# A change to a kernel

A Trainium2 kernel in Tile for eight cores. Each change is traced through the code before it is run; then its result is given, and at the end why.

## The inputs

From the reference program:

~~~python
D_MODEL = 1024
BATCH = 1
SEQ = 1024
DEPTH = 1
GRID_W = 64
CTX_LEN = 256
MIX_WIDTH = D_MODEL
FOURIER_HEAD_DIM = 64
FOURIER_WIDTH = MIX_WIDTH // 4
FOURIER_HEADS = FOURIER_WIDTH // FOURIER_HEAD_DIM
SSD_WIDTH = MIX_WIDTH - FOURIER_WIDTH
SSD_HEAD_DIM = 64
SSD_HEADS = SSD_WIDTH // SSD_HEAD_DIM
SSD_GROUPS = 4
SSD_STATE = 128
GROUP_STATE = SSD_GROUPS * SSD_STATE
CONV_WIDTH = 3
CHUNK = 128
D_FF = 2816
N_MOD = 9
MACARON_WEIGHT = 0.5
EPS = 1e-6
CONV_DIM = GROUP_STATE + SSD_WIDTH + GROUP_STATE
PROJ_WIDTH = FOURIER_WIDTH + SSD_WIDTH + CONV_DIM + 2 * SSD_HEADS
kernel_name = 'hybrid_fourier_ssd_dit_layer'
_drawn_inputs = setup_float32
def setup_float32(seed: int = 0) -> dict:
    key = jax.random.key(0)
    ks = iter(jax.random.split(key, 32))
    f32 = jnp.float32
    L = DEPTH
    def normal(shape, scale=1.0):
        return scale * jax.random.normal(next(ks), shape, f32)
    def gain(shape):
        return 1.0 + 0.1 * jax.random.normal(next(ks), shape, f32)
    d = {}
    d['x'] = normal((BATCH, SEQ, D_MODEL))
    d['c'] = normal((BATCH, D_MODEL))
    d['ctx'] = normal((BATCH, CTX_LEN, D_MODEL))
    d['c_ctx'] = normal((D_MODEL,))
    d['ada_w'] = normal((L, D_MODEL, N_MOD * D_MODEL), D_MODEL ** -0.5)
    d['ada_b'] = normal((L, N_MOD * D_MODEL), 0.02)
    d['ffn1_norm_pre'] = gain((L, D_MODEL))
    d['ffn1_norm_post'] = gain((L, D_MODEL))
    d['ffn1_w_gate'] = normal((L, D_MODEL, D_FF), D_MODEL ** -0.5)
    d['ffn1_w_up'] = normal((L, D_MODEL, D_FF), D_MODEL ** -0.5)
    d['ffn1_w_down'] = normal((L, D_FF, D_MODEL), D_FF ** -0.5)
    d['mix_norm_pre'] = gain((L, D_MODEL))
    d['mix_norm_post'] = gain((L, D_MODEL))
    d['w_in'] = normal((L, D_MODEL, PROJ_WIDTH), D_MODEL ** -0.5)
    d['fourier_w'] = normal((L, FOURIER_HEADS, FOURIER_HEAD_DIM, FOURIER_HEAD_DIM), FOURIER_HEAD_DIM ** -0.5)
    d['conv_w'] = normal((L, CONV_WIDTH, CONV_DIM), CONV_WIDTH ** -0.5)
    d['conv_b'] = normal((L, CONV_DIM), 0.02)
    dt_init = jnp.exp(jax.random.uniform(next(ks), (L, 2, SSD_HEADS), f32, math.log(1e-3), math.log(1e-1)))
    d['dt_bias'] = dt_init + jnp.log(-jnp.expm1(-dt_init))
    d['a_log'] = jnp.log(jax.random.uniform(next(ks), (L, 2, SSD_HEADS), f32, 1.0, 16.0))
    d['d_skip'] = gain((L, SSD_HEADS))
    d['ssd_norm'] = gain((L, SSD_WIDTH))
    d['w_out'] = normal((L, MIX_WIDTH, D_MODEL), MIX_WIDTH ** -0.5)
    d['ffn2_norm_pre'] = gain((L, D_MODEL))
    d['ffn2_norm_post'] = gain((L, D_MODEL))
    d['ffn2_w_gate'] = normal((L, D_MODEL, D_FF), D_MODEL ** -0.5)
    d['ffn2_w_up'] = normal((L, D_MODEL, D_FF), D_MODEL ** -0.5)
    d['ffn2_w_down'] = normal((L, D_FF, D_MODEL), D_FF ** -0.5)
    return d
def setup_float32(seed=0):
    import zlib
    import numpy as np
    out = dict(_drawn_inputs(seed))
    spreads = {}
    factors = {'ctx': 4.456, 'c_ctx': 2.676, 'conv_b': 5.161, 'd_skip': 4.935}
    for name, (base, spread) in spreads.items():
        noise = np.random.default_rng([zlib.crc32(name.encode()), seed]).standard_normal(out[name].shape)
        drawn = base * np.exp(spread * noise) if base else spread * noise
        out[name] = jnp.asarray(drawn.astype(out[name].dtype))
    for name, factor in factors.items():
        out[name] = (out[name] * factor).astype(out[name].dtype)
    return out
def setup_inputs():
    return {k: jnp.asarray(v).astype(jnp.bfloat16) for k, v in setup_float32(0).items()}
~~~

## The kernel

This version passes the check below. Parts that the changes do not touch are left out, as marked.

~~~python
import contextlib
import numpy as np
import ml_dtypes
import concourse.bass as bass
from concourse import mybir
BF = mybir.dt.bfloat16
F32 = mybir.dt.float32
ACT = mybir.ActivationFunctionType
ALU = mybir.AluOpType
G8 = [list(range(8))]
ORD = {mybir.EngineType.PE, mybir.EngineType.Activation, mybir.EngineType.DVE, mybir.EngineType.SP}
NX = 130
NCX = 34
NT = NX + NCX
EPS = 1e-6
RING = 20
NEG = -1.0e9
def input_shard_spec():
    r8 = ("core_a", "core_b", "hbm")
    return {"ada_w": (None, r8, None), "c": (None, r8), "c_ctx": (r8,)}
def _consts():
    i = np.arange(128)
    t, l = i[:, None], i[None, :]
    eye = np.eye(128)
    u = (t <= l) * 1.0
    lo = (t >= l) * 1.0
    us = (t < l) * 1.0
    ls = (t > l) * 1.0
    mf = np.where(t > l, NEG, 0.0)
    mb = np.where(t < l, NEG, 0.0)
    ang = 2 * np.pi * np.outer(np.arange(64), np.arange(64)) / 64.0
    c2 = np.kron(np.eye(2), np.cos(ang)) / 256.0
    s2 = np.kron(np.eye(2), -np.sin(ang)) / 256.0
    shared = np.concatenate([eye, u, lo, us, ls, -u, -lo, mf, mb, c2, s2], axis=1)
    percore = np.zeros((8, 128, 2048 + 4 + 36 + 64 + 4), np.float32)
    scan = np.zeros((8, 16, 192), np.float32)
    k8 = np.arange(8)
    for r in range(8):
        j = np.arange(1024)[:, None]
        ll = r * 128 + np.arange(128)[None, :]
        a = 2 * np.pi * ((j * ll) % 1024) / 1024.0
        tab = np.stack([np.cos(a), np.sin(a)], axis=1)
        tab = tab.reshape(8, 128, 2, 128).transpose(1, 0, 2, 3).reshape(128, 2048)
        percore[r, :, :2048] = tab
        percore[r, :, 2048:2052] = [1.0 * (r > 0), 1.0 * (r < 7), 1.0 * (r > 0), 1.0 * (r < 7)]
        sel = np.zeros((128, 36))
        if r > 0:
            sel[32 + 2 * (r - 1) + 1, 0] = 1
            sel[48 + 2 * (r - 1) + 1, 2] = 1
        if r < 7:
            sel[32 + 2 * (r + 1), 1] = 1
            sel[48 + 2 * (r + 1), 35] = 1
        for q in range(32):
            sel[q, 3 + q] = 1
        percore[r, :, 2052:2088] = sel
        fwd = r < 4
        gt = (k8[:, None] > k8[None, :]) * 1.0
        lt = (k8[:, None] < k8[None, :]) * 1.0
        after, before = (gt, lt) if fwd else (lt, gt)
        ax = np.concatenate([np.repeat(after, 8, axis=1), np.ones((8, 64))], axis=1)
        ac = np.concatenate([np.zeros((8, 64)), np.repeat(after, 8, axis=1)], axis=1)
        bx = np.repeat(before, 8, axis=1)
        scan[r, 0::2] = np.concatenate([ax, bx], axis=1)
        scan[r, 1::2] = np.concatenate([ac, np.ones((8, 64))], axis=1)
        m = np.full((2, 8, 8, 8, 8), NEG)
        for mm in range(8):
            m[1, :, mm, :, mm] = 0.0
            for jj in range(8):
                src = range(jj) if fwd else range(jj + 1, 8)
                for ii in src:
                    m[0, ii, mm, jj, mm] = 0.0
        percore[r, :, 2088:2152] = m.reshape(128, 64)
        percore[r, 96:, 2152] = 1
        percore[r, 0, 2153] = 1
        percore[r, 1, 2154] = 1
    return shared.astype(ml_dtypes.bfloat16), percore.astype(ml_dtypes.bfloat16), scan.astype(np.float32)
def kernel(tc, ins, outs):
    nc = tc.nc
    out = outs[0]
    sh_np, pc_np, sc_np = _consts()
    d_sh = nc.inline_tensor(sh_np, name="shconst")
    d_pc = nc.inline_tensor(pc_np, name="pcconst")
    d_sc = nc.inline_tensor(sc_np, name="scconst")
    pid = nc.sync.partition_id()
    vpid = nc.vector.partition_id()
    with (
        contextlib.ExitStack() as es,
        tc.sbuf_pool(name="const", bufs=1) as cp,
        tc.sbuf_pool(name="wg", bufs=1) as wpool,
        tc.sbuf_pool(name="act", bufs=1) as ap_,
        tc.psum_pool(name="ps", bufs=1) as pp,
    ):
        _ms = es.enter_context(tc.manual_schedule(engines=ORD))
        def sb(shape, dt, name, bufs=1, tag=None):
            return ap_.tile(shape, dt, name=name, tag=tag or name, bufs=bufs)
        def ps(shape, name, dt=F32, tag=None, bufs=2):
            return pp.tile(shape, dt, name=name, tag=tag or name, bufs=bufs)
        rows = lambda ap: ap.rearrange("(r p) -> r p", p=128)
        cvec = cp.tile([128, 2], BF, name="cvec")
        nc.sync.dma_start(out=cvec[:, 0:1], in_=ins["c"][0].rearrange("(p o) -> p o", o=1))
        nc.scalar.dma_start(out=cvec[:, 1:2], in_=ins["c_ctx"][:].rearrange("(p o) -> p o", o=1))
        awx = sb([128, 6144], BF, "awx", tag="bigA")
        awb = sb([128, 3072], BF, "awb", tag="bigB")
        nc.sync.dma_start(out=awx[:, 0:2048], in_=ins["ada_w"][0][:, 0:2048])
        sh = cp.tile([128, 11 * 128], BF, name="sh")
        nc.scalar.dma_start(out=sh[:, 0:128], in_=d_sh[:, 0:128])
        IDN, U, L, US, LS, NU, NL, MF, MB, C2, S2 = (sh[:, i * 128:(i + 1) * 128] for i in range(11))
        xr = sb([128, 1024], BF, "xr", tag="cat")
        nc.sync.dma_start(out=xr[:], in_=ins["x"][0, bass.ds(pid * 128, 128), :])
        xc = sb([64, 1024], BF, "xc", tag="orow")
        nc.sync.dma_start(out=xc[0:32, :], in_=ins["ctx"][0, bass.ds(pid * 32, 32), :])
        nc.scalar.dma_start(out=xc[32:48, :], in_=ins["x"][0].rearrange("(c r) d -> c r d", r=128)[:, 0:128:127, :])
        nc.scalar.dma_start(out=xc[48:64, :], in_=ins["ctx"][0].rearrange("(c r) d -> c r d", r=32)[:, 0:32:31, :])
        v1 = cp.tile([80, 128], BF, name="v1")
        nc.scalar.dma_start(out=v1[0:72, :], in_=rows(ins["ada_b"][0]))
        nc.scalar.dma_start(out=v1[72:80, :], in_=rows(ins["ffn1_norm_pre"][0]))
        pc = cp.tile([128, 2156], BF, name="pc")
        nc.sync.dma_start(out=pc[:, 2048:2156], in_=d_pc[bass.ds(pid, 1), :, 2048:2156].rearrange("o p f -> p (o f)"))
        CT = pc[:, 0:2048].rearrange("p (i s l) -> p i s l", i=8, s=2)
        HM = pc[:, 2048:2052]
        SEL = pc[0:64, 2052:2088]
        SMASK = pc[:, 2088:2152]
        CMASK, E0, E1 = pc[:, 2152:2153], pc[0:2, 2153:2154], pc[0:2, 2154:2155]
        v3 = cp.tile([40, 128], BF, name="v3")
        v2 = cp.tile([48, 128], BF, name="v2")
        rowv = cp.tile([128, 1852], BF, name="rowv")
        nc.gpsimd.memset(rowv[:], 0.0)
        scn = cp.tile([16, 192], F32, name="scn")
        fw = cp.tile([128, 2, 128], BF, name="fw")
        nc.gpsimd.memset(fw[:], 0.0)
        def ada_load(t0, nt):
            dst = awb[:] if t0 == 16 else awx[:, 2048:6144]
            nc.sync.dma_start(out=dst, in_=ins["ada_w"][0][:, t0 * 128:(t0 + nt) * 128])
        late = []
        def small(o, i):
            late.append(lambda: nc.sync.dma_start(out=o, in_=i))
        for j, n in enumerate(["ffn1_norm_post", "mix_norm_pre", "mix_norm_post", "ffn2_norm_pre", "ffn2_norm_post"]):
            small(v3[8 * j:8 * j + 8, :], rows(ins[n][0]))
        small(v2[0:42, :], ins["conv_w"][0].rearrange("k (t p) -> (k t) p", p=128))
        small(v2[42:48, :], rows(ins["ssd_norm"][0]))
        small(rowv[0:1, 0:1792], ins["conv_b"][0:1, :])
        small(rowv[0:1, 1792:1816], ins["dt_bias"][0:1].rearrange("o a b -> o (a b)"))
        small(rowv[0:1, 1816:1840], ins["a_log"][0:1].rearrange("o a b -> o (a b)"))
        small(rowv[0:1, 1840:1852], ins["d_skip"][0:1, :])
        small(scn[:], d_sc[bass.ds(pid, 1), :, :].rearrange("o p f -> p (o f)"))
        for pr in range(2):
            for hh in range(2):
                small(fw[64 * hh:64 * hh + 64, pr, 64 * hh:64 * hh + 64], ins["fourier_w"][0, 2 * pr + hh])
        chain = []
        DEP = mybir.DependencyInfo(mybir.DependencyClass.Sync, mybir.DependencyReason.DATA)
        gate = []
        def stream(out_, in_, depth):
            ins_ = nc.sync.dma_start(out=out_, in_=in_)
            ins_ = getattr(ins_, "ins", ins_)
            if gate:
                tc.add_manual_dep(ins_, gate.pop(), DEP)
            if depth and len(chain) >= depth:
                tc.add_manual_dep(ins_, chain[-depth].name, DEP)
            chain.append(ins_)
        def load_cols(w, c0, width, depth=0):
            t = wpool.tile([128, 8, 256], BF, name="wgt", tag="wg", bufs=RING)
            stream(t[:, :, 0:width], w[:, c0:c0 + width].rearrange("(k p) n -> p k n", p=128), depth)
            return t
        def load_down(w, q, depth=0):
            ts = []
            for f0 in (0, 8, 16):
                n = min(8, 22 - f0)
                t = wpool.tile([128, 8, 256], BF, name="wdt", tag="wg", bufs=RING)
                stream(t[:, 0:n, :], w[f0 * 128:(f0 + n) * 128, q * 256:(q + 1) * 256].rearrange("(k p) n -> p k n", p=128), depth)
                ts.append(t)
            return ts
        def load_ffn(pre, depth=0, hook=None):
            g, u = [], []
            for i in range(11):
                g.append(load_cols(ins[pre + "_w_gate"][0], i * 256, 256, depth))
                if hook:
                    hook(2 * i)
                u.append(load_cols(ins[pre + "_w_up"][0], i * 256, 256, depth))
                if hook:
                    hook(2 * i + 1)
            dn = []
            for q in range(4):
                dn.append(load_down(ins[pre + "_w_down"][0], q, depth))
                if hook:
                    hook(22 + q)
            return g, u, dn
        sc = cp.tile([128, 2], BF, name="sc")
        nc.scalar.activation(sc[:], cvec[:], ACT.Silu)
        mhalf = cp.tile([128, 1], F32, name="mhalf")
        nc.vector.memset(mhalf[:], -0.5)
        onesb = cp.tile([128, 512], BF, name="onesb")
        nc.vector.memset(onesb[:], 1.0)
        ones = onesb[:, 0:128]
        onesm = cp.tile([128, 1], BF, name="onesm")
        nc.vector.memset(onesm[:], 1.0 / 1024.0)
        mods = cp.tile([128, 72, 2], F32, name="mods")
        v1t = cp.tile([128, 128], F32, name="v1t")
        v2t = cp.tile([128, 48], F32, name="v2t")
        def ada_part(t0, nt, name, tag):
            pa = ps([128, 32, 2], "pa", tag="s", bufs=1)
            for t in range(nt):
                nc.tensor.matmul(pa[:, t, :], lhsT=(awb if t0 == 16 else awx)[:, (t + 16 * (t0 == 40)) * 128:(t + 1 + 16 * (t0 == 40)) * 128], rhs=sc[:],
                                 start=True, stop=True, skip_group_check=True)
            mine = cp.tile([128, 2 * nt], F32, name="mine" + name)
            mc = nc.vector.tensor_copy(mine[:], pa[:, 0:nt, :].rearrange("p t v -> p (t v)"))
            allp = sb([128, 8, 2 * nt], F32, "allp" + name, tag=tag)
            with tc.collective(replica_groups=G8, shared_outs=[allp[:]], sems=1) as cc:
                inc = cc.remote_dma_broadcast_einops(allp[:], mine[:], remote_sem=cc.sems[0], repeat="R p f -> S p R f")
                trig = cc.last_trigger
                cc.wait_inc(cc.sems[0], inc, acquire=[allp[:]])
            mv = mods[:, t0:t0 + nt, :]
            def finish():
                nc.vector.tensor_reduce(out=mv.rearrange("p t v -> p (t v)"), in_=allp[:].rearrange("p r f -> p f r"), axis=mybir.AxisListType.X, op=ALU.add)
                nc.vector.tensor_tensor(mv, mv, v1t[:, t0:t0 + nt].unsqueeze(2).to_broadcast([128, nt, 2]), op=ALU.add)
            return finish, getattr(mc, "ins", mc)
        def scale_vec(mi, gi, name):
            t = cp.tile([128, 8, 2], F32, name=name)
            nc.vector.scalar_tensor_tensor(t[:], mods[:, mi * 8:mi * 8 + 8, :], 1.0,
                                           v1t[:, gi:gi + 8].unsqueeze(2).to_broadcast([128, 8, 2]),
                                           op0=ALU.add, op1=ALU.mult)
            return t
        def gate_vec(mi, gi, w, name):
            t = cp.tile([128, 8, 2], F32, name=name)
            nc.vector.scalar_tensor_tensor(t[:], mods[:, mi * 8:mi * 8 + 8, :], w,
                                           v1t[:, gi:gi + 8].unsqueeze(2).to_broadcast([128, 8, 2]),
                                           op0=ALU.mult, op1=ALU.mult)
            return t
        pt2 = ps([128, 512], "pt2", tag="g")
        nc.tensor.matmul(pt2[:, 0:80], lhsT=v1[:], rhs=IDN[0:80, 0:80], start=True, stop=True)
        nc.vector.tensor_copy(v1t[:, 0:80], pt2[:, 0:80])
        fin_a, trig_a = ada_part(0, 16, "a", "gy")
        def hook(i):
            if i == 0:
                gate.append(trig_a.name)
            elif i == 5:
                ada_load(16, 24)
            if i >= 2 and late:
                late.pop(0)()
# ... lines 239 to 246 left out
        ms0b = sb([128, 2], BF, "ms0b")
        nc.gpsimd.tensor_tensor(ms0b[:], ms0[:], mhalf[:, 0:1].to_broadcast([128, 2]), op=ALU.pow)
        XT = sb([128, 8, NT], BF, "XT", bufs=2, tag="X2")
        for q in range(3):
# ... lines 251 to 271 left out
        def ssq_mm(p, sq, k, n):
            m = n // 2
            for b in range(2):
                nc.tensor.matmul(p[0:m, b:b + 1], lhsT=sq[:, k, b * m:b * m + m], rhs=onesm[:],
                                 start=(k == 0 and b == 0), stop=(k == 7), skip_group_check=True)
        def affine_k(h, xn, k, A, bi, groups):
            g = None
            for (c0, c1, v) in groups:
                a, s_ = A[:, k, v:v + 1], mods[:, bi * 8 + k, v:v + 1]
                if v == 1 and k not in (3, 7):
                    g = nc.gpsimd.tensor_scalar(h[:, k, c0:c1], xn[:, k, c0:c1], a, s_, op0=ALU.mult, op1=ALU.add)
                    g = getattr(g, "ins", g)
                elif v == 0 and k % 2 == 0:
                    nc.scalar.activation(h[:, k, c0:c1], xn[:, k, c0:c1], ACT.Identity, scale=a, bias=s_)
                else:
                    nc.vector.tensor_scalar(h[:, k, c0:c1], xn[:, k, c0:c1], a, s_, op0=ALU.mult, op1=ALU.add)
            return g
        def warm(n):
            p = ps([128, 512], "warm", tag="u")
            for _ in range(n):
                nc.tensor.matmul(p[:], lhsT=onesb[:, 0:128], rhs=onesb[:], start=True, stop=True, skip_group_check=True)
        def post_pre(ydts, X, sX, Gt, A, bi, groups):
# ... lines 294 to 298 left out
            def sums(k):
                for j, src in enumerate((sq[:, k, :], prods[:, 0, k, :], prods[:, 1, k, :])):
                    for b in range(2):
                        nc.tensor.matmul(p[0:m, 2 * j + b:2 * j + b + 1], lhsT=src[:, b * m:b * m + m], rhs=onesm[:],
                                         start=(k == 0 and j == 0 and b == 0), stop=(k == 7), skip_group_check=True)
# ... lines 304 to 318 left out
            nc.vector.tensor_scalar(ms[:], st6[:, 0:2], EPS, None, op0=ALU.add)
            nc.gpsimd.tensor_tensor(r12[:, 0:2], ms[:], mhalf[0:m, 0:1].to_broadcast([m, 2]), op=ALU.pow)
            t1 = sb([82, 2], F32, "t1")
            nc.vector.tensor_tensor(t1[:], st6[:, 2:4], r12[:, 0:2], op=ALU.mult)
# ... lines 323 to 326 left out
            nc.vector.tensor_copy(rb12[:, 0:2], r12[:, 0:2])
            nc.gpsimd.tensor_tensor(rb12[:, 2:4], t1[:], mhalf[0:m, 0:1].to_broadcast([m, 2]), op=ALU.pow)
            rbs = []
            for i in range(2):
# ... lines 331 to 335 left out
                warm((5, 3)[i])
                rbs.append(rb[:].unsqueeze(1).to_broadcast([128, 2, NT]))
            X2 = sb([128, 8, NT], BF, "X2", bufs=2)
            xn = sb([128, 8, NT], BF, "xn", bufs=1, tag="sq")
# ... lines 340 to 344 left out
            for q in range(4):
                s2 = slice(2 * q, 2 * q + 2)
                nc.vector.tensor_tensor(xn[:, s2, :], X2[:, s2, :], rbs[1], op=ALU.mult)
                for k in (2 * q, 2 * q + 1):
                    affine_k(h, xn, k, A, bi, groups)
            return X2, h
        def ffn_up(h, n, gw, uw, between=None, korder=range(8)):
            a = sb([128, 4096], BF, "ffa", tag="A")[:, 0:22 * NT].rearrange("p (f n) -> p f n", f=22)
            for i in range(11):
                pg = ps([128, 2, 256], "pg", tag="g")
                pu = ps([128, 2, 256], "pu", tag="u")
                if i == 0:
                    for j, k in enumerate(korder):
                        for w, p in ((gw[i], pg), (uw[i], pu)):
                            for f in range(2):
                                nc.tensor.matmul(p[:, f, 0:n], lhsT=w[:, k, f * 128:(f + 1) * 128], rhs=h[:, k, 0:n],
                                                 start=(j == 0 and f == 0), stop=(j == 7), skip_group_check=True)
                else:
                    for w, p in ((gw[i], pg), (uw[i], pu)):
                        for f in range(2):
                            for k in range(8):
                                nc.tensor.matmul(p[:, f, 0:n], lhsT=w[:, k, f * 128:(f + 1) * 128], rhs=h[:, k, 0:n],
                                                 start=(k == 0), stop=(k == 7), skip_group_check=True)
                if between:
                    between(i)
                sg = sb([128, 2, NT], BF, "sg", bufs=2)
                nc.scalar.activation(sg[:, :, 0:n], pg[:, :, 0:n], ACT.Silu)
                nc.vector.tensor_tensor(a[:, 2 * i:2 * i + 2, 0:n], pu[:, :, 0:n], sg[:, :, 0:n], op=ALU.mult)
            return a
        def ffn_down(a, n, dw):
            for dt in range(8):
                py = ps([128, 512], "py", tag="d", bufs=3)
                for f in range(22):
                    nc.tensor.matmul(py[:, 0:n], lhsT=dw[dt // 2][f // 8][:, f % 8, (dt % 2) * 128:(dt % 2) * 128 + 128], rhs=a[:, f, 0:n],
                                     start=(f == 0), stop=(f == 21))
                yield py[:, 0:n]
        GR = [(0, NX, 0), (NX, NT, 1)]
        GX = [(0, 128, 0)]
# ... lines 383 to 386 left out
        diag = cp.tile([128, 42, 128], BF, name="diag")
        a24 = cp.tile([128, 48], F32, name="a24")
        dbig = cp.tile([128, 768], BF, name="dbig")
        fm = cp.tile([128, 2, 256], BF, name="fm")
        gb = cp.tile([128, 1024], BF, name="gb")
        sX = cp.tile([82, 2], F32, name="sX")
        E0f = cp.tile([2, 2], F32, name="E0f")
        nc.vector.tensor_copy(E0f[:, 0:1], E0)
        nc.vector.tensor_copy(E0f[:, 1:2], E1)
        def between(i):
# ... lines 397 to 404 left out
            elif i == 6:
# ... lines 406 to 410 left out
                with tc.issue_after(later["pool"]):
                    for j in range(42):
                        nc.gpsimd.tensor_scalar(diag[:, j, :], IDN, v2t[:, j:j + 1], 1.0, op0=ALU.mult, op1=ALU.mult)
            elif i == 8:
                pb = ps([128, 512], "pb", tag="d", bufs=3)
# ... lines 416 to 426 left out
        for c0, wd in [(2816, 24), (2304, 256), (2560, 256), (1536, 256), (1792, 256), (2048, 256), (0, 256), (1024, 256), (1280, 256),
                       (256, 256), (512, 256), (768, 256)]:
            wcol[c0] = load_cols(win, c0, wd, 3)
            if c0 == 2560:
                nc.sync.dma_start(out=sh[:, 128:1408], in_=d_sh[:, 128:1408])
            if c0 == 768:
                ada_load(40, 32)
        wo = [load_cols(ins["w_out"][0], q * 256, 256, 3) for q in range(4)]
        nc.sync.dma_start(out=pc[:, 0:2048], in_=d_pc[bass.ds(pid, 1), :, 0:2048].rearrange("o p f -> p (o f)"))
        g2, u2 = [], []
        def load_gu(i, depth):
            g2.append(load_cols(ins["ffn2_w_gate"][0], i * 256, 256, depth))
            u2.append(load_cols(ins["ffn2_w_up"][0], i * 256, 256, depth))
        for i in range(2):
            load_gu(i, 2)
# ... lines 442 to 452 left out
        def proj(a0, n, eng):
            p = ps([128, 2, 256], "pj", tag="g")
            for a in range(2):
                col = 1024 + (a0 + a) * 128
                for k in range(8):
                    nc.tensor.matmul(p[:, a, 0:n], lhsT=wcol[col - col % 256][:, k, col % 256:col % 256 + 128], rhs=h[:, k, 0:n],
                                     start=(k == 0), stop=(k == 7), skip_group_check=True)
            if eng is nc.scalar:
                nc.scalar.activation(ut[:, a0:a0 + 2, 0:n], p[:, :, 0:n], ACT.Copy)
            else:
                nc.vector.tensor_copy(ut[:, a0:a0 + 2, 0:n], p[:, :, 0:n])
        def mask(t0, t1, ctx):
            for c0, st, m0 in ((0, 129, 0), (130, 33, 2))[0:2 if ctx else 1]:
                nc.vector.tensor_tensor(ut[:, t0:t1, c0:c0 + st + 1:st], ut[:, t0:t1, c0:c0 + st + 1:st],
                                        HM[:, m0:m0 + 2].unsqueeze(1).to_broadcast([128, t1 - t0, 2]), op=ALU.mult)
        def conv_rows(t0, w, win0, m0, brow, dst):
            p = ps([128, 512], "pcv", tag="u")
            nc.tensor.matmul(p[:, 0:w * 128], lhsT=ones, rhs=rowv[:, brow:brow + w * 128],
                             start=True, stop=False, skip_group_check=True)
            for a in range(w):
                for k in range(3):
                    nc.tensor.matmul(p[:, a * 128:(a + 1) * 128], lhsT=ut[:, t0 + a, win0 + k:win0 + k + 128], rhs=diag[:, k * 14 + t0 + a, :],
                                     start=False, stop=(k == 2), skip_group_check=True)
            nc.scalar.activation(dst[m0:128, :], p[m0:128, 0:w * 128], ACT.Silu)
        def conv_cols(t0, brow, dst):
            p = ps([128, 4, 128], "pcv", tag="u")
            for a in range(4):
                nc.tensor.matmul(p[:, a, :], lhsT=rowv[:, brow + a * 128:brow + (a + 1) * 128], rhs=ones,
                                 start=(a == 0), stop=False, skip_group_check=True)
                for k in range(3):
                    nc.tensor.matmul(p[:, a, :], lhsT=diag[:, k * 14 + t0 + a, :], rhs=ut[:, t0 + a, k:k + 128],
                                     start=False, stop=(k == 2), skip_group_check=True)
            nc.scalar.activation(dst[:], p[:], ACT.Silu)
# ... lines 486 to 496 left out
        proj(12, NT, nc.vector)
        mask(10, 14, True)
        pdc = ps([128, 512], "pdc", tag="s", bufs=1)
        d3 = dta[:].rearrange("p (b c) -> p b c", b=2)
# ... lines 501 to 511 left out
        lam = sb([16, 24], F32, "lam")
        with tc.collective(replica_groups=G8, shared_outs=[lam[:]], sems=1) as cc:
            inc = cc.remote_dma_broadcast_einops(lam[:], lam2[:], remote_sem=cc.sems[0], repeat="R p f -> S (R p) f")
            cc.wait_inc(cc.sems[0], inc, acquire=[lam[:]])
        xs = sb([128, 768], BF, "xs")
        xsc = sb([128, 768], BF, "xsc")
# ... lines 518 to 523 left out
        for t in xdc + [brc]:
            nc.gpsimd.memset(t[0:96, :], 0.0)
        rcv = sb([128, 16, 192], BF, "rcv")
        st = [sb([128, 8, 192], BF, "st%d" % i) for i in range(2)]
        def scaled(dst, src, m0, vec, b, eng):
            hv = lambda t: t[m0:128, b * 384:(b + 1) * 384].rearrange("p (h e) -> p h e", e=64)
            eng.tensor_tensor(hv(dst), hv(src), vec[m0:128, 6 * b:6 * b + 6].unsqueeze(2).to_broadcast([128 - m0, 6, 64]), op=ALU.mult)
# ... lines 531 to 544 left out
        allc = sb([128, 8, 64], F32, "allc", tag="prc")
        cm = tc.collective(replica_groups=G8, shared_outs=[rcv[:], pqa[:], allc[:]], sems=3)
        cc = cm.__enter__()
        rinc = []
        def state_send(kind):
            base = 64 if kind == 0 else 0
            rinc.append(cc.remote_dma_broadcast_einops(rcv[base:base + 64, :, :], st[kind][:], remote_sem=cc.sems[0], rearrange="R (n m) S f -> S (R m) n f", sizes={"m": 8}))
            return getattr(cc.last_trigger, "ins", cc.last_trigger)
        proj(4, NT, nc.scalar)
        conv_rows(10, 4, 34, 96, 1280, brc)
        proj(6, NT, nc.vector)
        mask(4, 8, True)
        conv_rows(10, 4, 0, 0, 1280, br)
        conv_rows(4, 3, 34, 96, 512, xsc[:, 0:384])
        conv_rows(4, 3, 0, 0, 512, xs[:, 0:384])
        proj(8, NT, nc.vector)
        mask(8, 10, True)
        for d in range(2):
            scaled(xdc[d], xsc, 96, dec[:, 24 + 12 * d:36 + 12 * d], 0, nc.gpsimd)
        for d in range(2):
            scaled(xd[d], xs, 0, dec[:, 12 * d:12 * d + 12], 0, nc.vector)
        conv_rows(7, 3, 34, 96, 896, xsc[:, 384:768])
        conv_rows(7, 3, 0, 0, 896, xs[:, 384:768])
        for d in range(2):
            scaled(xdc[d], xsc, 96, dec[:, 24 + 12 * d:36 + 12 * d], 1, nc.gpsimd)
        state_mm(0, 0, (nc.scalar, nc.scalar))
        state_mm(1, 0, (nc.scalar, nc.vector))
# ... lines 572 to 590 left out
        trig_x = state_send(1)
        gate.append(trig_x.name)
        for i in range(2, 7):
            load_gu(i, 2)
# ... lines 595 to 598 left out
        proj(2, NX, nc.scalar)
        mask(0, 4, False)
        ppq = ps([128, 2, 256], "ppq", tag="g")
        for a in range(2):
            nc.tensor.matmul(ppq[:, a, :], lhsT=uf[:, a, :], rhs=fm[:, a, :], start=True, stop=True, skip_group_check=True)
        pq = sb([128, 512], BF, "pq")
        nc.vector.tensor_copy(pq[:], ppq[:].rearrange("p a f -> p (a f)"))
        qinc = cc.remote_dma_broadcast_einops(pqa[:], pq[:], remote_sem=cc.sems[1], repeat="R p f -> S p R f")
        pa = ps([128, 32, 2], "pa", tag="s", bufs=1)
        for t in range(32):
            nc.tensor.matmul(pa[:, t, :], lhsT=awx[:, (16 + t) * 128:(17 + t) * 128], rhs=sc[:], start=True, stop=True, skip_group_check=True)
        minec = cp.tile([128, 64], F32, name="minec")
        nc.vector.tensor_copy(minec[:], pa[:].rearrange("p t v -> p (t v)"))
        ainc = cc.remote_dma_broadcast_einops(allc[:], minec[:], remote_sem=cc.sems[2], repeat="R p f -> S p R f")
        cc.wait_inc(cc.sems[0], sum(rinc), acquire=[rcv[:]])
        cc.wait_inc(cc.sems[1], qinc, acquire=[pqa[:]])
        cc.wait_inc(cc.sems[2], ainc, acquire=[allc[:]])
        cm.__exit__(None, None, None)
        lmine = sb([16, 3], F32, "lmine")
        nc.vector.tensor_copy(lmine[:], lam[:, bass.ds(vpid * 3, 3)])
        la = sb([16, 3, 128], F32, "la")
        for j in range(3):
            nc.gpsimd.tensor_scalar(la[:, j, :], scn[:, 0:128], lmine[:, j:j + 1], 1.0, op0=ALU.mult, op1=ALU.mult)
        for d in range(2):
            for b in range(2):
                scaled(xw[d], xs, 0, dtv[:, 12 * d:12 * d + 12], b, nc.gpsimd)
        bt = sb([128, 4, 128], BF, "bt")
        ct = sb([128, 4, 128], BF, "ct")
# ... lines 627 to 632 left out
            for j in range(2 if half == 0 else 1):
                for k in range(8):
                    nc.tensor.matmul(pz[:, j * 256:(j + 1) * 256], lhsT=h[:, k, 1:129], rhs=wcol[256 + c + j * 256][:, k, :],
                                     start=(k == 0), stop=(k == 7), skip_group_check=True)
            wd = 512 if half == 0 else 256
            nc.scalar.activation(zs[:, c:c + wd], pz[:, 0:wd], ACT.Silu)
        nc.scalar.preload_act_table(ACT.Exp)
        pcb = ps([128, 4, 128], "pcb", tag="g")
        for g in range(4):
            nc.tensor.matmul(pcb[:, g, :], lhsT=bt[:, g, :], rhs=ct[:, g, :], start=True, stop=True, skip_group_check=True)
        cb = sb([128, 4, 128], BF, "cb")
        nc.vector.tensor_copy(cb[:], pcb[:])
        psw = ps([128, 3, 64], "psw", tag="s", bufs=1)
        for j in range(3):
            nc.tensor.matmul(psw[:, j, :], lhsT=la[:, j, :], rhs=scn[:, 128:192], start=True, stop=True, skip_group_check=True)
        wm = sb([128, 3, 64], F32, "wm")
        nc.vector.tensor_tensor(wm[:], psw[:], SMASK.unsqueeze(1).to_broadcast([128, 3, 64]), op=ALU.add)
        wsc = sb([128, 3, 64], BF, "wsc")
        nc.scalar.activation(wsc[:], wm[:], ACT.Exp)
        xk = sb([128, 768], BF, "xk")
        nc.vector.tensor_tensor(xk[:], xs[:], dbig[:], op=ALU.mult)
        big = sb([128, 6144], BF, "ssdbig", tag="bigA")
        Mt = big[:, 0:3072].rearrange("p (u j l) -> p u j l", u=8, j=3)
        Ce = big[:, 3072:6144].rearrange("p (u j l) -> p u j l", u=8, j=3)
        hs = sb([128, 8, 3, 64], BF, "hs", tag="st0")
        hprev = sb([128, 8, 192], BF, "hprev", tag="st1")
        order = [0, 4, 1, 5, 2, 6, 3, 7]
        def e_front(u_):
            tri = (U, L)[u_ // 4]
            pe = ps([128, 3, 128], "pe", tag="d", bufs=3)
            for j in range(3):
                nc.tensor.matmul(pe[:, j, :], lhsT=dta[:, u_ * 3 + j:u_ * 3 + j + 1].to_broadcast([128, 128]), rhs=tri,
                                 start=(j == 0), stop=False, skip_group_check=True)
            eb = sb([128, 3, 128], BF, "eb", bufs=2)
            nc.scalar.activation(eb[:], pe[:], ACT.Exp)
            return pe, eb
        def e_back(u_, pe, eb):
            ntri, msk = ((NU, MF), (NL, MB))[u_ // 4]
            nc.tensor.matmul(pe[:], lhsT=ntri, rhs=dta[:, u_ * 3:u_ * 3 + 3].unsqueeze(2).to_broadcast([128, 3, 128]),
                             start=False, stop=False, skip_group_check=True)
            nc.tensor.matmul(pe[:], lhsT=IDN, rhs=msk.unsqueeze(1).to_broadcast([128, 3, 128]), start=False, stop=True, skip_group_check=True)
            ee = sb([128, 3, 128], BF, "ee", bufs=2)
            nc.scalar.activation(ee[:], pe[:], ACT.Exp)
            g = u_ % 4
            nc.vector.tensor_tensor(Ce[:, u_], eb[:], ct[:, g:g + 1, :].to_broadcast([128, 3, 128]), op=ALU.mult)
            nc.vector.tensor_tensor(Mt[:, u_], ee[:], cb[:, g:g + 1, :].to_broadcast([128, 3, 128]), op=ALU.mult)
        def scan():
            for j in range(3):
                p = ps([128, 512], "ph", tag="g")
                for z in range(2):
                    nc.tensor.matmul(p[64 * z:64 * z + 64, :], lhsT=wsc[:, j, :], rhs=rcv[:, 8 * z:8 * z + 8, j * 64:(j + 1) * 64],
                                     start=True, stop=True, skip_group_check=True)
                if j == 1:
                    nc.vector.tensor_copy(hs[:, :, j, :], p[:].rearrange("p (n e) -> p n e", e=64))
                else:
                    nc.scalar.activation(hs[:, :, j, :], p[:].rearrange("p (n e) -> p n e", e=64), ACT.Copy)
            with tc.collective(replica_groups=G8, shared_outs=[hprev[:]], sems=1) as cc:
                inc = 0
                for z in range(2):
                    inc += cc.remote_dma_broadcast_einops(hprev[64 * z:64 * z + 64, :, :], hs[64 * z:64 * z + 64].rearrange("p n h e -> p (n h e)"),
                                                          remote_sem=cc.sems[0], rearrange="R (S m) (n f) -> S (n m) R f", sizes={"m": 8, "n": 8})
                t = getattr(cc.last_trigger, "ins", cc.last_trigger)
                cc.wait_inc(cc.sems[0], inc, acquire=[hprev[:]])
            return t
        prev = None
        for i, u_ in enumerate(order):
            cur = (u_,) + e_front(u_)
            if prev:
                e_back(*prev)
            prev = cur
            if i == 2:
                trig_h = scan()
        e_back(*prev)
        nc.scalar.preload_act_table(ACT.Silu)
        gate.append(trig_h.name)
        for i in range(7, 11):
            load_gu(i, 0)
        d2 = [load_down(ins["ffn2_w_down"][0], q) for q in range(4)]
        py2 = [ps([128, 512], "pyy", tag="u") for _ in range(2)]
        for b in range(2):
            nc.tensor.matmul(py2[b][:, 0:384], lhsT=IDN, rhs=xk[:, b * 384:(b + 1) * 384], start=True, stop=False, skip_group_check=True)
            for hh in range(6):
                hd = b * 6 + hh
                for d in range(2):
                    nc.tensor.matmul(py2[b][:, hh * 64:hh * 64 + 64], lhsT=Mt[:, d * 4 + hd // 3, hd % 3, :], rhs=xw[d][:, hd * 64:hd * 64 + 64],
                                     start=False, stop=False, skip_group_check=True)
        mvc = mods[:, 40:72, :]
        nc.vector.tensor_reduce(out=mvc.rearrange("p t v -> p (t v)"), in_=allc[:].rearrange("p r f -> p f r"), axis=mybir.AxisListType.X, op=ALU.add)
        nc.vector.tensor_tensor(mvc, mvc, v1t[:, 40:72].unsqueeze(2).to_broadcast([128, 32, 2]), op=ALU.add)
        Gtm = gate_vec(5, 96, 1.0, "Gtm")
        A2, Gt2 = scale_vec(7, 104, "A2"), gate_vec(8, 112, 0.5, "Gt2")
        def row_of(vec):
            gdg = sb([128, 8, 128], BF, "gdg", tag="st0")
            nc.vector.tensor_tensor(gdg[:], IDN.unsqueeze(1).to_broadcast([128, 8, 128]), vec[:, :, 0:1].to_broadcast([128, 8, 128]), op=ALU.mult)
            for hf in range(2):
                pgb = ps([128, 512], "pgb", tag="d", bufs=3)
                nc.tensor.matmul(pgb[:], lhsT=ones, rhs=gdg[:, 4 * hf:4 * hf + 4, :], start=True, stop=True, skip_group_check=True)
                nc.scalar.activation(gb[:, hf * 512:(hf + 1) * 512], pgb[:], ACT.Copy)
        gy = sb([128, 768], BF, "gy")
        gsq = sb([128, 768], BF, "gsq")
        gss = [sb([128, 2], F32, "gss%d" % b) for b in range(2)]
        yb = sb([128, 768], BF, "yb")
        cat = sb([128, 8, 128], BF, "cat", tag="cat")
        for b in range(2):
            for hh in range(6):
                hd = b * 6 + hh
                for d in range(2):
                    u_ = d * 4 + hd // 3
                    nc.tensor.matmul(py2[b][:, hh * 64:hh * 64 + 64], lhsT=Ce[:, u_, hd % 3, :], rhs=hprev[:, u_, (hd % 3) * 64:(hd % 3) * 64 + 64],
                                     start=False, stop=(d == 1), skip_group_check=True)
        row_of(Gtm)
        pfo = ps([128, 2, 128], "pfo", tag="g")
        for a in range(2):
            for i in range(8):
                for s in range(2):
                    nc.tensor.matmul(pfo[:, a, :], lhsT=pqa[:, i, a * 256 + s * 128:a * 256 + (s + 1) * 128], rhs=CT[:, i, s, :],
                                     start=(i == 0 and s == 0), stop=(i == 7 and s == 1), skip_group_check=True)
        for b in range(2):
            sl = slice(b * 384, b * 384 + 384)
            nc.vector.tensor_tensor(gy[:, sl], py2[b][:, 0:384], zs[:, sl], op=ALU.mult)
            g0, g1_ = 2 * b * 192, (2 * b + 1) * 192
            nc.scalar.activation(gsq[:, g0:g0 + 192], gy[:, g0:g0 + 192], ACT.Square, accum_out=gss[b][:, 0:1])
            nc.vector.scalar_tensor_tensor(gsq[:, g1_:g1_ + 192], gy[:, g1_:g1_ + 192], 1.0, gy[:, g1_:g1_ + 192], op0=ALU.mult, op1=ALU.mult, accum_out=gss[b][:, 1:2])
            nc.vector.tensor_scalar(gss[b][:], gss[b][:], 1.0 / 192.0, EPS, op0=ALU.mult, op1=ALU.add)
            nc.gpsimd.tensor_tensor(gss[b][:], gss[b][:], mhalf[:, 0:1].to_broadcast([128, 2]), op=ALU.pow)
        nc.scalar.activation(cat[:, 0:2, :], pfo[:], ACT.Copy)
        po = [ps([128, 512], "po", tag="g") for _ in range(2)]
        def outproj(ks, hf):
            for k in ks:
                for c in range(2):
                    nc.tensor.matmul(po[hf][:, c * 256:(c + 1) * 256], lhsT=cat[:, k, :], rhs=wo[2 * hf + c][:, k, :],
                                     start=(k == 0 and c == 0), stop=(k == 7), skip_group_check=True)
        for b in range(2):
            for g in (2 * b, 2 * b + 1):
                nc.vector.tensor_scalar(yb[:, g * 192:(g + 1) * 192], gy[:, g * 192:(g + 1) * 192], gss[b][:, g % 2:g % 2 + 1], None, op0=ALU.mult)
            pyt = ps([128, 3, 128], "pyt", dt=BF, tag="d", bufs=3)
            for t in range(3):
                nc.tensor.transpose(pyt[:, t, :], yb[:, (3 * b + t) * 128:(3 * b + t + 1) * 128], IDN)
            for t in range(3):
                w = v2t[:, 42 + 3 * b + t:43 + 3 * b + t]
                if b == 1:
                    nc.vector.tensor_scalar(cat[:, 2 + 3 * b + t, :], pyt[:, t, :], w, None, op0=ALU.mult)
                else:
                    nc.scalar.activation(cat[:, 2 + 3 * b + t, :], pyt[:, t, :], ACT.Copy, scale=w)
            if b == 0:
                for hf in range(2):
                    outproj(range(0, 5), hf)
            else:
                for hf in range(2):
                    outproj(range(5, 8), hf)
        def row_part(parts, i, ms):
            if i == 0:
                nc.vector.tensor_scalar(ms[:], parts[:, 0:1], 1.0 / 1024.0, EPS, op0=ALU.mult, op1=ALU.add)
            else:
                nc.vector.scalar_tensor_tensor(ms[:], parts[:, i:i + 1], 1.0 / 1024.0, ms[:], op0=ALU.mult, op1=ALU.add)
        def row_rstd(ms):
            r = sb([128, 1], F32, "rr", bufs=2)
            nc.gpsimd.tensor_tensor(r[:], ms[:], mhalf[:, 0:1], op=ALU.pow)
            return r
        ms1, ms2, ms3 = (sb([128, 1], F32, "rms%d" % i) for i in range(3))
        yrow = sb([128, 1024], BF, "yrow", tag="prc")
        xrow = sb([128, 1024], BF, "xrow")
        jk = sb([128, 512], BF, "jk", tag="gsq")
        q1 = sb([128, 2], F32, "q1")
        q2 = sb([128, 2], F32, "q2")
        hs2 = [slice(0, 512), slice(512, 1024)]
        for hf in range(2):
            nc.scalar.activation(jk[:], po[hf][:], ACT.Square, accum_out=q1[:, hf:hf + 1])
        nc.vector.tensor_tensor(yrow[:, 0:512], po[0][:], gb[:, 0:512], op=ALU.mult)
        row_part(q1, 0, ms1)
        row_part(q1, 1, ms1)
        warm(16)
        r1 = row_rstd(ms1)
        nc.vector.tensor_tensor(yrow[:, 512:1024], po[1][:], gb[:, 512:1024], op=ALU.mult)
        for hf in range(2):
            cs = hs2[hf]
            nc.vector.tensor_scalar(yrow[:, cs], yrow[:, cs], r1[:, 0:1], None, op0=ALU.mult)
            nc.vector.tensor_tensor(xrow[:, cs], xar[:, cs], yrow[:, cs], op=ALU.add)
            nc.scalar.activation(jk[:], xrow[:, cs], ACT.Square, accum_out=q2[:, hf:hf + 1])
        row_part(q2, 0, ms2)
        row_part(q2, 1, ms2)
        r2 = row_rstd(ms2)
        xnr = sb([128, 1024], BF, "xnr", tag="yg")
        h = sb([128, 8, NT], BF, "h", bufs=1)
        pts = [ps([128, 4, 128], "pxt", dt=BF, tag="d", bufs=3) for _ in range(2)]
        for hf in range(2):
            nc.vector.tensor_scalar(xnr[:, hf * 512:(hf + 1) * 512], xrow[:, hf * 512:(hf + 1) * 512], r2[:, 0:1], None, op0=ALU.mult)
        for k in range(8):
            nc.tensor.transpose(pts[k // 4][:, k % 4, :], xnr[:, k * 128:(k + 1) * 128], IDN)
        for k in range(8):
            a, s_ = A2[:, k, 0:1], mods[:, 48 + k, 0:1]
            if k < 4:
                nc.scalar.activation(h[:, k, 0:128], pts[0][:, k, :], ACT.Identity, scale=a, bias=s_)
            else:
                nc.vector.tensor_scalar(h[:, k, 0:128], pts[1][:, k - 4, :], a, s_, op0=ALU.mult, op1=ALU.add)
        def between2(i):
            if i == 4:
                row_of(Gt2)
        act2 = ffn_up(h, 128, g2, u2, between2, (0, 4, 1, 5, 2, 6, 3, 7))
        orow = sb([128, 1024], BF, "orow")
        qs = sb([128, 4], F32, "qs")
        jk = sb([128, 256], BF, "jk", tag="gsq")
        for q in range(4):
            py = ps([128, 512], "py", tag="d", bufs=3)
            for f in range(22):
                nc.tensor.matmul(py[:, 0:256], lhsT=act2[:, f, 0:128], rhs=d2[q][f // 8][:, f % 8, :], start=(f == 0), stop=(f == 21))
            nc.scalar.activation(jk[:], py[:, 0:256], ACT.Square, accum_out=qs[:, q:q + 1])
            if q < 3:
                nc.vector.tensor_tensor(yrow[:, q * 256:(q + 1) * 256], py[:, 0:256], gb[:, q * 256:(q + 1) * 256], op=ALU.mult)
            row_part(qs, q, ms3)
        nc.vector.tensor_tensor(yrow[:, 768:1024], py[:, 0:256], gb[:, 768:1024], op=ALU.mult)
        rr = row_rstd(ms3)
        ogb = [wpool.tile([128, 8, 256], BF, name="og", tag="wg", bufs=RING) for _ in range(4)]
        with tc.collective(replica_groups=G8, shared_outs=[o[:] for o in ogb], sems=4) as cc:
            incs = []
            for q in range(4):
                cs = slice(q * 256, (q + 1) * 256)
                nc.vector.scalar_tensor_tensor(orow[:, cs], yrow[:, cs], rr[:, 0:1], xrow[:, cs], op0=ALU.mult, op1=ALU.add)
                og = ogb[q][:]
                incs.append((og, cc.remote_dma_broadcast_einops(og, orow[:, cs], remote_sem=cc.sems[q], repeat="R p f -> S p R f")))
            for q in range(4):
                og, inc = incs[q]
                cc.wait_inc(cc.sems[q], inc, acquire=[og])
                nc.sync.dma_start(out=out[0].rearrange("(r p) d -> p r d", p=128)[:, :, q * 256:(q + 1) * 256], in_=og)
~~~

## The check

Each version is built for the chip and then run in the instruction-level simulator with its race detector on. The run must end, and the outputs must be finite and agree with the reference within bounds. A version can fail by a data race, a semaphore race, a deadlock, NaN or inf, wrong values, a read of memory that it has not written, or a refusal by the build. The simulator fills memory that was never written with NaN and refuses most reads of bytes that still belong to an earlier tile. Tile gives a tile its slot at its first write; tiles of one tag take their slots in the order in which the code first writes them, while other ready work may be reordered; a deadlock over slots is found when the kernel is built.

## Change 1, to the kernel above

~~~diff
--- before.py
+++ after.py
@@ -3,6 +3,7 @@
 import ml_dtypes
 import concourse.bass as bass
 from concourse import mybir
+from concourse.libnrt import PhysicalAddress, get_dma_mask_from_physical, logical_to_physical_core_id
 BF = mybir.dt.bfloat16
 F32 = mybir.dt.float32
 ACT = mybir.ActivationFunctionType
@@ -18,6 +19,14 @@
 def input_shard_spec():
     r8 = ("core_a", "core_b", "hbm")
     return {"ada_w": (None, r8, None), "c": (None, r8), "c_ctx": (r8,)}
+def _to_rank0(arm):
+    node = arm.node_id_4 & 1
+    base = arm.logical - arm.logical % 8
+    ps = arm.pa.phys
+    assert logical_to_physical_core_id(arm.logical, node, trn_type="TRN2") == ps
+    pd = logical_to_physical_core_id(base, node, trn_type="TRN2")
+    mask = get_dma_mask_from_physical(ps, pd)
+    return arm.logical % 8, PhysicalAddress.from_phys(pd), mask, bin(mask).count("1")
 def _consts():
     i = np.arange(128)
     t, l = i[:, None], i[None, :]
@@ -830,6 +839,9 @@
                 row_of(Gt2)
         act2 = ffn_up(h, 128, g2, u2, between2, (0, 4, 1, 5, 2, 6, 3, 7))
         orow = sb([128, 1024], BF, "orow")
+        ogb = [wpool.tile([128, 8, 256], BF, name="og", tag="wg", bufs=RING) for _ in range(4)]
+        for o in ogb:
+            nc.gpsimd.memset(o[:], 0.0)
         qs = sb([128, 4], F32, "qs")
         jk = sb([128, 256], BF, "jk", tag="gsq")
         for q in range(4):
@@ -842,15 +854,17 @@
             row_part(qs, q, ms3)
         nc.vector.tensor_tensor(yrow[:, 768:1024], py[:, 0:256], gb[:, 768:1024], op=ALU.mult)
         rr = row_rstd(ms3)
-        ogb = [wpool.tile([128, 8, 256], BF, name="og", tag="wg", bufs=RING) for _ in range(4)]
         with tc.collective(replica_groups=G8, shared_outs=[o[:] for o in ogb], sems=4) as cc:
-            incs = []
             for q in range(4):
                 cs = slice(q * 256, (q + 1) * 256)
                 nc.vector.scalar_tensor_tensor(orow[:, cs], yrow[:, cs], rr[:, 0:1], xrow[:, cs], op0=ALU.mult, op1=ALU.add)
-                og = ogb[q][:]
-                incs.append((og, cc.remote_dma_broadcast_einops(og, orow[:, cs], remote_sem=cc.sems[q], repeat="R p f -> S p R f")))
+            for arm in tc.SwitchCoreId([mybir.EngineType.Pool], n=512):
+                r, pa0, mask, n = _to_rank0(arm)
+                for q in range(4):
+                    cc.remote_dma(ogb[q][:, r, :], orow[:, q * 256:(q + 1) * 256], remote_sem=cc.sems[q],
+                                  pid=pa0.pnc, routing_id=pa0.rid, dma_engine_mask=mask)
+                if r == 0:
+                    for q in range(4):
+                        cc.wait_inc(cc.sems[q], 4 * 16 + 4 * 8, acquire=[ogb[q][:]])
             for q in range(4):
-                og, inc = incs[q]
-                cc.wait_inc(cc.sems[q], inc, acquire=[og])
-                nc.sync.dma_start(out=out[0].rearrange("(r p) d -> p r d", p=128)[:, :, q * 256:(q + 1) * 256], in_=og)
+                nc.sync.dma_start(out=out[0].rearrange("(r p) d -> p r d", p=128)[:, :, q * 256:(q + 1) * 256], in_=ogb[q][:])
~~~

### Trace

1. The diff, in order.
 - Import hunk: three address helpers.
 - `_to_rank0(arm)`: returns the sender's rank, core 0's physical address, a DMA engine mask and its popcount.
 - `ogb` allocation: the four [128, 8, 256] BF tiles, tag "wg", move ahead of the down projection, and each gets `nc.gpsimd.memset(o[:], 0.0)`.
 - Collective body: `remote_dma_broadcast_einops` goes. A `SwitchCoreId` on Pool with `cc.remote_dma` replaces it, targeting `ogb[q][:, r, :]` on core 0 with `cc.sems[q]`.
 - Wait: `cc.wait_inc(cc.sems[q], 4 * 16 + 4 * 8, ...)` sits under `if r == 0:`.
 - Output: all cores still run the four `nc.sync.dma_start(out=...)` from `ogb`.

2. Slots. Does the earlier first write take a ring slot that is still needed? FFN1 uses 22 + 12 = 34 tiles (0 to 33), `wcol` 12 (34 to 45), `wo` 4 (46 to 49), `g2`/`u2` 22 (50 to 71) and `d2` 12 (72 to 83). `ogb` is 84 to 87. With RING = 20 they replace 64 to 67, which are `g2[7]`, `u2[7]`, `g2[8]`, `u2[8]`. The last readers of those are the matmuls of `ffn_up` at i = 7 and 8, issued before the memsets in the code. `d2` replaces 52 to 63, the tiles of i = 1 to 6. No tile waits on a later one, so no slot cycle appears.

3. Space. `ogb` keeps its tag, shape and count. `bufs` stays 20, so no SBUF growth.

4. Memset legality and neighbours. The operand is SBUF bf16, with no PSUM, so GpSimd may write it. The neighbour on Pool is `row_rstd(ms3)`, whose `pow` reads `ms` and `mhalf`, not `ogb`. Four memsets precede it in the code while the PE runs 4 x 22 matmuls of N = 256. This is a matter of time, not values.

5. Moved and new names. `ogb` is now bound before the loop that does not use it and before the collective that does. `rr`, `xrow` and `yrow` are unchanged. `orow` is written in four column blocks by VectorE before the switch. q = 0 writes columns 0 to 255 and q = 3 writes 768 to 1023; the sends read the same `cs` ranges. Every byte sent has a writer.

6. Shapes. `ogb[q][:, r, :]` is [128, 256], and `orow[:, q*256:(q+1)*256]` is [128, 256]. For r = 0, 3 and 7 the destinations are columns r*256 to r*256+255 of the 2048-element row: 0 to 255, 768 to 1023, 1792 to 2047. Eight senders are disjoint and together fill each tile on core 0. Partition comes from dim 0 in both.

7. Does core 0's memset race with an arriving write? The collective names all four tiles in `shared_outs`, and the memsets are earlier local writes to them. Tile orders local accesses, and a collective has ready signals that its peers wait for. The memset precedes the collective in the traced code, so core 0's ready signal has the memset as a predecessor. Whether raw `remote_dma` inherits that peer wait as the einops form does is builder behaviour not printed. No printed line shows it lost.

8. Wait count. Is 4*16 + 4*8 = 96 what arrives? Each of 8 ranks sends one DMA per q, on a separate semaphore per q. The helper's `n` is the mask popcount, but it is discarded after return. The constant asserts four sources with 16 engines and four with 8. The masks come from helper functions whose bodies are not printed. The Trainium skill says a die has four cores and that the engine choice fixes the route, which fits two classes of source, but it does not give the masks. No contradiction is shown; some doubt remains.

9. Waits on the other cores. The removed block had one wait per q on every core, with `acquire=[og]`. Now arms r = 1 to 7 have none. Nobody increments core 5's `cc.sems[q]`, because all sends target `pd`, computed from `base`. A wait there would have hung; its absence is therefore consistent. The local reads of `orow` end with the kernel and nothing rewrites `orow`.

10. What do cores 1 to 7 store? Trace rank 5. Its tiles are written by `nc.gpsimd.memset(o[:], 0.0)`. Its send goes to core 0's column block 5. No core sends to rank 5, and even its own block is not copied locally. Then `nc.sync.dma_start(out=out[0].rearrange(...)[:, :, q*256:(q+1)*256], in_=ogb[q][:])` runs outside the switch and the `if`. For q = 0 to 3 it covers all 1024 rows and all 1024 columns. Rank 5's whole `out` is zero. The same holds for ranks 1 to 7.

11. What does core 0 store? Block 0 from itself through the same remote path, blocks 1 to 7 from the others, after the four waits. The `acquire` on each `ogb[q]` makes the Pool wait the newest event on the tile, and the SP DMA depends on the tile. Core 0's data is right if the count of step 8 is right.

12. Are the zeros caught? The passing code makes every core gather the entire result and store it, so each core's `out` was complete. `input_shard_spec` shards only inputs, and no printed line declares that only core 0's output counts. The zeros are finite and written, so neither NaN nor a read of unwritten memory arises; the memset covers 8 x 256 in all four tiles. If each core's output is compared, seven are zero where the reference is not, well outside any bound. If only core 0 is compared, the change survives.

13. Weighing. Slots, space, shapes and the memset close. The semaphore total and the peer readiness of `remote_dma` rest on unseen builder code and stay as lesser risks. The one result certain on every schedule is that cores 1 to 7 store zeros over the full output. A check that demands agreement of the outputs is forecast to find finite wrong values, with a real remaining chance that only core 0's copy is compared.

Verdict before the run: it gives wrong values (chance of passing: 42 in 100).

### Result

The version passed the check.

## Why change 1 passed

A near version read memory that it had not written, or went out of bounds:

~~~text
concourse.bass_interp.WorkerFailure: Worker process crashed during simulation: 2 (exit code 1), 3 (exit code 1), 4 (exit code 1)
Worker 2 raised RuntimeError: Attempt to read data for sbuf tensor og_2687 (id: 249) accessed memory that's potentially conflicting with
- wgt_1887 (line 170, id: 190)
(The other workers' errors are in this exception's `raised`, and on stderr.)
~~~

From that version to this one:

~~~diff
--- before.py
+++ after.py
@@ -840,4 +840,7 @@
         act2 = ffn_up(h, 128, g2, u2, between2, (0, 4, 1, 5, 2, 6, 3, 7))
         orow = sb([128, 1024], BF, "orow")
+        ogb = [wpool.tile([128, 8, 256], BF, name="og", tag="wg", bufs=RING) for _ in range(4)]
+        for o in ogb:
+            nc.gpsimd.memset(o[:], 0.0)
         qs = sb([128, 4], F32, "qs")
         jk = sb([128, 256], BF, "jk", tag="gsq")
@@ -852,5 +855,4 @@
         nc.vector.tensor_tensor(yrow[:, 768:1024], py[:, 0:256], gb[:, 768:1024], op=ALU.mult)
         rr = row_rstd(ms3)
-        ogb = [wpool.tile([128, 8, 256], BF, name="og", tag="wg", bufs=RING) for _ in range(4)]
         with tc.collective(replica_groups=G8, shared_outs=[o[:] for o in ogb], sems=4) as cc:
             for q in range(4):
~~~

The easiest place to break is the store loop. All eight cores run `in_=ogb[q][:]`, yet every `cc.remote_dma` targets core 0, so on cores 1 to 7 nothing from the collective fills `ogb`. What keeps those reads legal is `nc.gpsimd.memset(o[:], 0.0)`: it is the tiles' first local write, so it claims the slots and writes every byte.

The near version lacked that line. Its worker 2 stopped on reading `og_2687`, whose bytes still conflicted with `wgt_1887`. The reader was likely the `out` store; the message does not name the instruction. By the ring count, the four slots last held `g2[7]`, `u2[7]`, `g2[8]` and `u2[8]`, all named `wgt`.

On core 0, `cc.wait_inc(..., 4 * 16 + 4 * 8, acquire=...)` announces 96 per slot, and the later store waits for it. Arms 1 to 7 announce nothing; the join pads them up to 96, so the stores after it do not hang. The helper bodies behind the masks are not printed; the pass fits a count of 96.

Cores 1 to 7 store zeros. The pass therefore implies that core 0's result is the one compared; the printed check does not say so.

The deciding rule comes from the message and the check's text: most reads need a tile that was written and owns its bytes.

On a chip. No chip run of this version is shown, and a pass in the simulator leaves that open.

The trace in hindsight. Step 13 went wrong in its forecast; step 12 is true as written. Step 10's trace of rank 5 is right: it stores zeros. Step 12 noted that "no printed line declares that only core 0's output counts" and gave the outcome under both readings; step 13 let that absence decide for wrong values. `_to_rank0`, the sends to `pd` alone and `if r == 0:` show that the change delivers the result to one core by design; they made that reading stronger but do not prove it, since the comparison itself is not printed.

Step 11 is false in "the Pool wait": `cc.wait_inc` by default executes nothing, and the later accesses of `ogb[q]` wait. Step 9 treats the other arms as having no count to meet; the join pads them to 96, which is why their stores do not hang. Step 12 did see that the memset prevents an unwritten read, but steps 4 and 13 gave it little weight. Step 2's slot count is right. Steps 7 and 8 left real questions open, and the run reported no fault there.

To carry over. When a broadcast to all cores becomes sends to one, check on each other core what first writes the tiles that shared code still reads. Settle which core's output is compared before calling a placeholder wrong.
